# A change to a kernel

A Trainium2 kernel in Tile for eight cores. Each change is traced through the code before it is run; then its result is given, and at the end why.

## The inputs

From the reference program:

~~~python
D_MODEL = 1024
BATCH = 1
SEQ = 256
DEPTH = 1
DEC_BATCH = 1
DEC_SEQ = 512
PAST_LEN = 128
MIX_WIDTH = D_MODEL
HG_HEADS = 4
HG_KEY_DIM = 128
HG_VAL_DIM = (MIX_WIDTH // 2) // HG_HEADS
HG_FWIDTH = HG_HEADS * HG_KEY_DIM
HG_WIDTH = HG_HEADS * HG_VAL_DIM
HG_CHUNK = 64
DA_HEADS = 4
DA_QK_DIM = 64
DA_VAL_DIM = 2 * DA_QK_DIM
DA_QK_WIDTH = DA_HEADS * 2 * DA_QK_DIM
DA_WIDTH = DA_HEADS * DA_VAL_DIM
ROT_DIM = DA_QK_DIM // 4
ROPE_THETA = 500000.0
Q_BLOCK = 128
N_EXPERTS = 16
CAPACITY_FACTOR = 2
D_FF = 2816
NORM_EPS = 1e-6
IN_WIDTHS = (HG_FWIDTH, HG_FWIDTH, HG_FWIDTH, HG_WIDTH, HG_WIDTH, DA_QK_WIDTH, DA_QK_WIDTH, DA_WIDTH)
IN_WIDTH = HG_FWIDTH * 3 + HG_WIDTH * 2 + DA_QK_WIDTH * 2 + DA_WIDTH
kernel_name = "hymba_hgrn2_diffattn_ec_moe_encoder"
_drawn_inputs = setup_float32
def setup_float32(seed: int = 0) -> dict:
    key = jax.random.key(0)
    ks = jax.random.split(key, 20)
    def nrm(k, shape, scale):
        return jax.random.normal(k, shape, jnp.float32) * scale
    def gain(k, shape):
        return 1.0 + 0.02 * jax.random.normal(k, shape, jnp.float32)
    return {
        "x_prompt": nrm(ks[0], (BATCH, SEQ, D_MODEL), 1.0),
        "x_sample": nrm(ks[1], (DEC_BATCH, DEC_SEQ, D_MODEL), 1.0),
        "norm1_w": gain(ks[2], (DEPTH, D_MODEL)),
        "w_in": nrm(ks[3], (DEPTH, D_MODEL, IN_WIDTH), D_MODEL ** -0.5),
        "hg_lb_fwd": nrm(ks[4], (DEPTH + 1, HG_FWIDTH), 0.1),
        "hg_lb_bwd": nrm(ks[5], (DEPTH + 1, HG_FWIDTH), 0.1),
        "hg_norm_w": gain(ks[6], (DEPTH, HG_VAL_DIM)),
        "q_norm_w": gain(ks[7], (DEPTH, DA_QK_DIM)),
        "k_norm_w": gain(ks[8], (DEPTH, DA_QK_DIM)),
        "lambda_q1": nrm(ks[9], (DEPTH, DA_QK_DIM), 0.1),
        "lambda_k1": nrm(ks[10], (DEPTH, DA_QK_DIM), 0.1),
        "lambda_q2": nrm(ks[11], (DEPTH, DA_QK_DIM), 0.1),
        "lambda_k2": nrm(ks[12], (DEPTH, DA_QK_DIM), 0.1),
        "subln_w": gain(ks[13], (DEPTH, DA_VAL_DIM)),
        "w_out": nrm(ks[14], (DEPTH, MIX_WIDTH, D_MODEL), MIX_WIDTH ** -0.5),
        "norm2_w": gain(ks[15], (DEPTH, D_MODEL)),
        "router_w": nrm(ks[16], (DEPTH, D_MODEL, N_EXPERTS), D_MODEL ** -0.5),
        "w1": nrm(ks[17], (DEPTH, N_EXPERTS, D_MODEL, D_FF), D_MODEL ** -0.5),
        "w3": nrm(ks[18], (DEPTH, N_EXPERTS, D_MODEL, D_FF), D_MODEL ** -0.5),
        "w2": nrm(ks[19], (DEPTH, N_EXPERTS, D_FF, D_MODEL), D_FF ** -0.5),
    }
def setup_float32(seed=0):
    import zlib
    import numpy as np
    out = dict(_drawn_inputs(seed))
    spreads = {}
    factors = {'hg_lb_fwd': 8.0,
     'hg_lb_bwd': 8.0,
     'hg_norm_w': 4.407,
     'q_norm_w': 3.783,
     'k_norm_w': 4.399,
     'lambda_q1': 5.688,
     'lambda_k1': 8.0,
     'subln_w': 3.867,
     'norm2_w': 4.108,
     'lambda_q2': 7.163,
     'lambda_k2': 8.0}
    for name, (base, spread) in spreads.items():
        noise = np.random.default_rng([zlib.crc32(name.encode()), seed]).standard_normal(out[name].shape)
        drawn = base * np.exp(spread * noise) if base else spread * noise
        out[name] = __import__('jax').numpy.asarray(drawn.astype(out[name].dtype))
    for name, factor in factors.items():
        out[name] = (out[name] * factor).astype(out[name].dtype)
    return out
def setup_inputs():
    return {k: jnp.asarray(v).astype(jnp.bfloat16) for k, v in setup_float32(0).items()}
~~~

## The kernel

This version passes the check below. Parts that the changes do not touch are left out, as marked.

~~~python
import math
import numpy as np
import concourse.bass as bass
from concourse import mybir
from concourse.kernels.custom_comms.operand import get_peer_info
from concourse.libnrt import PhysicalAddress, logical_to_physical_core_id
BF = mybir.dt.bfloat16
F16 = mybir.dt.float16
F32 = mybir.dt.float32
U16 = mybir.dt.uint16
ALU = mybir.AluOpType
ACT = mybir.ActivationFunctionType
AX = mybir.AxisListType
RG = [list(range(8))]
NFLY = 3
HOLD1 = 19
HOLD2 = 29
WOUT_AT = 12
EPS = 1e-6
GRP = [(0, 256), (256, 512)]
def input_shard_spec():
    e = ("core_a", "core_b", "hbm")
    return {
        "w1": (None, e, None, None),
        "w3": (None, e, None, None),
        "w2": (None, e, None, None),
        "hg_lb_fwd": (None, e),
        "hg_lb_bwd": (None, e),
    }
def _consts():
    i = np.arange(128)
    ident = np.eye(128)
    blk = i[:, None] // 64 == i[None, :] // 64
    rot = np.zeros((128, 128))
    for o in (0, 64):
        for m in range(8):
            rot[o + m + 8, o + m] = -1.0
            rot[o + m, o + m + 8] = 1.0
    same = i[:, None] // 32 == i[None, :] // 32
    mf = same & (i[:, None] <= i[None, :])
    mb = same & (i[:, None] >= i[None, :])
    tri = i[:, None] < i[None, :]
    iota = np.tile(np.arange(64)[None, :], (128, 1))
    return np.concatenate([ident, blk, rot, mf, mb, tri, iota], 1).astype(np.int8)
def _rope():
    inv = 1.0 / (500000.0 ** (np.arange(0, 16, 2, dtype=np.float32) / np.float32(16)))
    ang = np.arange(512, dtype=np.float32)[None, :] * inv.astype(np.float32)[:, None]
    c = np.concatenate([np.cos(ang), np.cos(ang)], 0)
    s = np.concatenate([np.sin(ang), np.sin(ang)], 0)
    return np.concatenate([c, s], 1).astype(np.float32)
def kernel(tc, ins, outs):
    nc = tc.nc
    V, S, G, T, SP = nc.vector, nc.scalar, nc.gpsimd, nc.tensor, nc.sync
    SYNC = lambda: mybir.DependencyInfo(mybir.DependencyClass.Sync, mybir.DependencyReason.DATA)
    cst_d = nc.inline_tensor(_consts(), name="cst")
    rope_d = nc.inline_tensor(_rope(), name="rope")
    coef_d = nc.inline_tensor(np.array([[1, 0], [0, -1]] * 4, dtype=np.float32), name="coef")
    pid = SP.partition_id()
    x_in = [ins["x_prompt"][0], ins["x_sample"][0]]
    def xrows(t0, n):
        return x_in[0][t0:t0 + n, :] if t0 < 256 else x_in[1][t0 - 256:t0 - 256 + n, :]
    NOS = lambda: mybir.DependencyInfo(mybir.DependencyClass.NoSync, mybir.DependencyReason.DATA)
    after = lambda a, b: tc.add_manual_dep(a.ins, b.ins.name, NOS(), reason="order")
    SET6 = "natural_log_exp_and_others"
    K = 1024
    with tc.sbuf_pool(name="per", bufs=1) as per, tc.psum_pool(name="ps", bufs=8) as ps, \
            tc.sbuf_pool(name="ar", bufs=1) as ar:
        def P(shape, dt=F32):
            return ps.tile(shape, dt, tag="ps", name="ps")
        def A(name, shape, dt, kb):
            return ar.tile(shape, dt, name=name, tag=name, offset=int(kb * K))
        cst = per.tile([128, 832], F16, name="cst")
        cst8 = per.tile([128, 832], mybir.dt.int8, name="cst8")
        prm = per.tile([128, 24], BF, name="prm")
        prf = per.tile([128, 24], F32, name="prf")
        idf = per.tile([128, 128], F32, name="idf")
        idb = per.tile([128, 128], BF, name="idb")
        rwf = per.tile([128, 8, 16], F32, name="rwf")
        rw = per.tile([128, 8, 16], BF, name="rw")
        aff_all = per.tile([128, 6, 17], F32, name="aff_all")
        ident = cst[:, 0:128]
        tri16 = cst[:, 640:768]
        iota64 = cst[:, 768:832]
        ones16 = per.tile([128, 128], F16, name="ones16")
        onesn = per.tile([128, 128], BF, name="onesn")
        ls = per.tile([128, 8], F32, name="ls")
        def warm(n, prev):
            pw = P([128, 512])
            last = prev
            for _ in range(n):
                m = T.matmul(pw[:], lhsT=cst[:, 0:128], rhs=cst[:, 0:512], start=True, stop=True)
                if last is not None:
                    after(m, last)
                last = m
            return last
        ring = [4 * i for i in range(25)] + [140 + 4 * i for i in range(13)]
        NS = len(ring)
        order = list(range(WOUT_AT, WOUT_AT + 4)) + [i for i in range(NS) if not WOUT_AT <= i < WOUT_AT + 4]
        slots = ring + [ring[i] for i in order]
        wd = []
        for e in range(2):
            for c in range(11):
                for nm in ("w1", "w3"):
                    wd.append((nm, e, c, 0))
        for c in range(4):
            for e in range(2):
                for part in range(3):
                    wd.append(("w2", e, c, part))
        wd[WOUT_AT:WOUT_AT] = [("wo", q, 0, 0) for q in range(4)]
        wtiles = {}
        dmas = []
        wptr = [0]
        holds = []
        def load_w(upto):
            while wptr[0] < upto:
                k = wptr[0]
                wptr[0] += 1
                nm, e, c, part = wd[k]
                off = slots[k]
                if nm == "wo":
                    t = A(f"w{k}", [128, 2, 1024], BF, off)
                    src = ins["w_out"][0][256 * e:256 * e + 256, :].rearrange("(k p) c -> p k c", p=128)
                    dst = t[:]
                else:
                    t = A(f"w{k}", [128, 8, 256], BF, off)
                    if nm != "w2":
                        src = ins[nm][0, e][:, c * 256:(c + 1) * 256].rearrange("(kt p) c -> p kt c", p=128)
                        dst = t[:]
                    else:
                        n = 8 if part < 2 else 6
                        src = ins["w2"][0, e][part * 1024:part * 1024 + n * 128, c * 256:(c + 1) * 256].rearrange("(kt p) c -> p kt c", p=128)
                        dst = t[:, 0:n, :]
                d = SP.dma_start(out=dst, in_=src)
                for h0, trig in holds:
                    if k >= h0:
                        tc.add_manual_dep(d.ins, trig.ins.name, SYNC(), reason="after a send")
                if len(dmas) >= NFLY:
                    tc.add_manual_dep(d.ins, dmas[-NFLY].ins.name, SYNC(), reason="in flight")
                dmas.append(d)
                wtiles[wd[k]] = t
        xt = A("xt", [128, 6, 1024], BF, 104)
        win = A("win", [128, 8, 640], BF, 92)
        S.preload_act_table_set(SET6)
        sel = A("sel", [128, 672], BF, 194.5)
        pidg = G.partition_id()
        G.memset(sel[:], 0.0)
        SP.dma_start(out=xt[:, 0, :], in_=xrows(0, 128))
        SP.dma_start(out=cst8[:], in_=cst_d[:, :])
        nrm = per.tile([16, 128], BF, name="nrm")
        G.dma_start(out=nrm[0:8, :], in_=ins["norm1_w"][0].rearrange("(k p) -> k p", p=128))
        G.dma_start(out=nrm[8:16, :], in_=ins["norm2_w"][0].rearrange("(k p) -> k p", p=128))
        for j in range(1, 6):
            SP.dma_start(out=xt[:, j, :], in_=xrows(128 * j, 128))
        wsrc = ins["w_in"][0].rearrange("(kt p) c -> p kt c", p=128)
        for rr, nm in ((0, "hg_lb_fwd"), (64, "hg_lb_bwd")):
            for l in range(2):
                G.dma_start(out=prm[rr:rr + 64, 16 + l:17 + l], in_=ins[nm][l].rearrange("(p o) -> p o", o=1))
        G.dma_start(out=prm[0:64, 18:19], in_=ins["q_norm_w"][0].rearrange("(p o) -> p o", o=1))
        G.dma_start(out=prm[64:128, 18:19], in_=ins["k_norm_w"][0].rearrange("(p o) -> p o", o=1))
        blocks = [(512, 128), (1024, 192), (0, 0), (2048, 64), (2560, 256), (3072, 320)]
        for c0, w0 in blocks:
            SP.dma_start(out=win[:, :, w0:w0 + 64], in_=wsrc[:, :, bass.ds(pid * 64 + c0, 64)])
        for c0, w0 in [(1536, 384), (3584, 512)]:
            SP.dma_start(out=win[:, :, w0:w0 + 128], in_=wsrc[:, :, bass.ds((pid // 2) * 128 + c0, 128)])
        csT = A("csT", [128, 1024], F32, 184)
        cosT, sinT = csT[:, 0:512], csT[:, 512:1024]
        V.memset(cosT, 1.0)
        V.memset(sinT, 0.0)
        yo = [155.5 + 1.5 * i for i in range(8)]
        Y = {nm: A(nm, [128, 768], BF, yo[i]) for i, nm in enumerate(("K64", "Q64", "K32", "Q32", "Qd", "Kd"))}
        Sst = A("Sst", [128, 6, 128], F16, 172)
        attL = A("attL", [128, 6, 128], F16, 173.5)
        attB = A("attB", [128, 6, 128], F16, 176.5)
        qT = A("qT", [128, 768], F32, 181)
        snd = A("snd", [128, 8, 144], F16, 188)
        for nm in ("K64", "Q64", "K32", "Q32"):
            V.memset(Y[nm][:], 0.0)
        V.tensor_copy(cst[:], cst8[:])
        V.tensor_copy(idb[:], ident)
        G.tensor_copy(sel[:].rearrange("p (j w) -> p j w", w=112)[:, :, 0:16], idb[:, bass.ds(pidg * 16, 16)].unsqueeze(1).to_broadcast([128, 6, 16]))
        lamt = per.tile([64, 4], BF, name="lamt")
        for q, nm in enumerate(("lambda_q1", "lambda_k1", "lambda_q2", "lambda_k2")):
            G.dma_start(out=lamt[:, q:q + 1], in_=ins[nm][0].rearrange("(p o) -> p o", o=1))
        coef = per.tile([128, 2], F32, name="coef")
        G.dma_start(out=coef[:], in_=coef_d[bass.ds(pidg, 1), :].to_broadcast([128, 2]))
        for o in (0, 64):
            G.dma_start(out=csT[o:o + 16, :], in_=rope_d[:, :])
        G.dma_start(out=prm[:, 19:20], in_=ins["hg_norm_w"][0].rearrange("(p o) -> p o", o=1))
        G.dma_start(out=prm[:, 20:21], in_=ins["subln_w"][0].rearrange("(p o) -> p o", o=1))
        G.dma_start(out=rw[:], in_=ins["router_w"][0].rearrange("(p k) e -> p k e", k=8))
        G.dma_start(out=prm[:, 8:16], in_=ins["norm2_w"][0].rearrange("(p k) -> p k", k=8))
        xo = A("xo", [96, 1024], BF, 102)
        load_w(HOLD1)
        EE = mybir.EngineType
        ss = per.tile([128, 12], F32, name="ss")
        rstd = ss[:, 6:12]
        jka = A("jka", [128, 1024], BF, 128)
        jkv = A("jkv", [128, 1024], BF, 130)
        xs = A("xs", [128, 6, 1024], F16, 116)
        xT = A("xT", [128, 8, 768], F16, 80)
        f_, b_ = slice(0, 64), slice(64, 128)
        lb = per.tile([128, 8], F32, name="lb")
        qs = 128.0 ** -0.5
        lpr = per.tile([64, 2], F32, name="lpr")
        sgn = per.tile([128, 2], F32, name="sgn")
        qw = per.tile([128, 1], F32, name="qw")
        bqk = per.tile([128, 3, 6], F32, name="bqk")
        dec = per.tile([128, 6], F32, name="dec")
        dg = A("dg", [128, 6, 128], F16, 141)
        vv = A("vv", [128, 6, 256], F16, 167.5)
        mx = per.tile([128, 6], F32, name="mx")
        den = per.tile([128, 6], F32, name="den")
        c128 = lambda ap: ap.rearrange("c (b m) -> c b m", m=128)
        def to_send(dst_, c0, n):
            j0, j1 = c0 // 128, (c0 + n) // 128
            dst = dst_[:, :, 16 * j0:16 * j1]
            return dst.rearrange("c s (j p) -> c j s p", p=16)
        def tokv(ap):
            return ap.rearrange("c (j s p) -> c j s p", s=8, p=16)
        def proj(w0):
            res = [P([128, n]) for c0, n in GRP]
            for kt in range(8):
                for (c0, n), pp in zip(GRP, res):
                    T.matmul(pp[:], lhsT=win[:, kt, w0:w0 + 128], rhs=xT[:, kt, c0:c0 + n], start=kt == 0, stop=kt == 7)
            return res
        def proj1(w0, g):
            c0, n = GRP[g]
            pp = P([128, n])
            for kt in range(8):
                T.matmul(pp[:], lhsT=win[:, kt, w0:w0 + 128], rhs=xT[:, kt, c0:c0 + n], start=kt == 0, stop=kt == 7)
            return pp
        def values(j):
            pp = P([128, 2, 256])
            for i in range(2):
                for kt in range(8):
                    T.matmul(pp[:, i, :], lhsT=xT[:, kt, 128 * (j + i):128 * (j + i) + 128], rhs=win[:, kt, 384:640], start=kt == 0, stop=kt == 7)
            return pp
        with tc.manual_schedule(engines={EE.DVE, EE.Activation, EE.PE, EE.Pool}):
            V.memset(ls[:, 6:7], EPS)
            V.memset(ls[:, 7:8], 1.0)
            V.memset(sgn[0:64, 0:1], 1.0)
            V.memset(sgn[64:128, 0:1], -1.0)
# ... lines 243 to 250 left out
            def own_rows(js):
                for j in js:
                    for c in range(2):
                        T.matmul(pxo[c][:], lhsT=sel[:, 96 * j:96 * j + 96], rhs=xt[:, j, 512 * c:512 * c + 512], start=j == 0, stop=j == 5)
            own_rows(range(4))
            def sq(j):
                if j % 2 == 0:
                    S.activation(jka[:], xt[:, j, :], ACT.Square, accum_out=ss[:, j:j + 1])
                else:
                    V.scalar_tensor_tensor(jkv[:], xt[:, j, :], 1.0, xt[:, j, :], ALU.mult, ALU.mult, accum_out=ss[:, j:j + 1])
            def rs_(j):
                S.activation(rstd[:, j:j + 2], ss[:, j:j + 2], ACT.Ln, scale=1.0 / 1024.0, bias=ls[:, 6:7])
                S.activation(rstd[:, j:j + 2], rstd[:, j:j + 2], ACT.Exp, scale=-0.5)
            def xs_(j):
                for q in (j, j + 1):
                    V.tensor_scalar(xs[:, q, :], xt[:, q, :], rstd[:, q:q + 1], None, ALU.mult)
# ... lines 267 to 279 left out
            for jp, kts in ((0, range(6)), (2, range(6)), (4, range(6)), (0, (6, 7)), (2, (6, 7)), (4, (6, 7))):
                if jp == 2 and len(kts) == 6:
                    own_rows((4, 5))
                    for c in range(2):
                        S.activation(xo[:, 512 * c:512 * c + 512], pxo[c][:], ACT.Copy)
                for kt in kts:
                    for j in (jp, jp + 1):
                        T.transpose(pts[kt][:, 128 * j:128 * j + 128], xs[:, j, 128 * kt:128 * kt + 128], ident)
            for kt in range(8):
                if kt in (1, 4, 6):
                    S.activation(xT[:, kt, :], pts[kt][:], ACT.Copy, scale=prf[:, kt:kt + 1])
                else:
                    V.tensor_scalar(xT[:, kt, :], pts[kt][:], prf[:, kt:kt + 1], None, ALU.mult)
            V.tensor_copy(prf[:, 16:19], prm[:, 16:19])
            V.tensor_sub(lb[:, 0:1], prf[:, 17:18], prf[:, 16:17])
# ... lines 295 to 307 left out
            KK = A("KK", [128, 768], BF, 134.5)
            QQ = A("QQ", [128, 768], BF, 136)
# ... lines 310 to 332 left out
            S.activation(G2[:], Tf[:], ACT.Ln, scale=lb[:, 3:4], bias=lb[:, 4:5])
            pa.append(proj1(256, 1))
            sa = A("sa", [128, 768], BF, 122)
            ac = A("ac", [128, 768], F16, 116)
# ... lines 337 to 353 left out
            Z = Z2[:, 1:769]
# ... lines 355 to 359 left out
            for c0, n in GRP:
                pn.append(P([128, n]))
                T.matmul(pn[-1][:], lhsT=blkb[:], rhs=sa[:, c0:c0 + n], start=True, stop=True)
            pq.append(proj1(0, 1))
            for (c0, n), pp in zip(GRP, pn):
                S.activation(rq[:, c0:c0 + n], pp[:], ACT.Ln, bias=ls[:, 6:7])
# ... lines 366 to 379 left out
            def dlev(L, D, eng):
                nb = 768 // (2 * L)
                v3 = lambda t: t[:].rearrange("c (b h l) -> c b h l", h=2, l=L)
                R = Z.rearrange("c (b m) -> c b m", m=2 * L)[:, :, L:L + 1].to_broadcast([128, nb, L])
                Z3 = Z.rearrange("c (b h l) -> c b h l", h=2, l=L)
                eng.tensor_tensor(v3(D)[:, :, 0, :], R, Z3[:, :, 0, :], ALU.subtract)
                eng.tensor_tensor(v3(D)[:, :, 1, :], Z3[:, :, 1, :], R, ALU.subtract)
            def ymul(L, Wt, Y_, src, hf, eng=V):
                v3 = lambda t: t[:].rearrange("c (b h l) -> c b h l", h=2, l=L)
                eng.tensor_tensor(v3(Y_)[f_, :, hf, :], v3(src)[f_, :, hf, :], v3(Wt)[f_, :, hf, :], ALU.mult)
                eng.tensor_tensor(v3(Y_)[b_, :, 1 - hf, :], v3(src)[b_, :, 1 - hf, :], v3(Wt)[b_, :, 1 - hf, :], ALU.mult)
            D32 = A("D32", [128, 768], F32, 140.5)
            G.tensor_tensor(Dd[:].rearrange("c (b m) -> c b m", m=32), Z.rearrange("c (b m) -> c b m", m=32), r32, ALU.subtract)
# ... lines 393 to 405 left out
            for c0, n in GRP:
                pr.append(P([128, n]))
                T.matmul(pr[-1][:], lhsT=rotf[:], rhs=qn[:, c0:c0 + n], start=True, stop=True)
            for c0, n in GRP:
                G.tensor_tensor(qc[:, c0:c0 + n], qn[:, c0:c0 + n], cosT[:, 0:n], ALU.mult)
            G.tensor_tensor(c128(D2[:]), c128(Z), bqk[:, 1, :].unsqueeze(2).to_broadcast([128, 6, 128]), ALU.subtract)
            dlev(32, D32, V)
            V.tensor_scalar(Dd[:], Dd[:], 85.0, -85.0, ALU.min, ALU.max)
            S.activation(Wb_[2][:], D32[:], ACT.Exp)
            S.activation(vv[:, 0:2, :], pv0[:], ACT.Copy)
# ... lines 416 to 444 left out
            ymul(32, Wb_[2], Y["K32"], KK, 0, G)
            for i, rr in enumerate((f_, b_)):
                G.tensor_copy(snd[rr, :, 96:144].rearrange("c s (j p) -> c j s p", p=16), tokv(qs_[b_, 384 * i:384 * i + 384]))
            def pview(g):
                c0, n = GRP[g]
                po_ = 0 if c0 else 4096
                return pall[:, po_:po_ + n // 128 * n].rearrange("p (i n) -> p i n", n=n)
            def score_mm(j):
                c0, n = GRP[j > 1]
                pp = P([128, n])
                T.matmul(pp[:], lhsT=qT[:, 128 * j:128 * j + 128], rhs=kT[:, c0:c0 + n], start=True, stop=True)
                return pp
            def score_max(j, pp):
                V.tensor_reduce(mx[:, j:j + 1], pp[:], AX.X, ALU.max, negate=True)
                S.activation(pview(int(j > 1))[:, j - (2 if j > 1 else 0), :], pp[:], ACT.Exp, bias=mx[:, j:j + 1], accum_out=den[:, j:j + 1])
            def score_scale(j, eng=V):
                V.reciprocal(den[:, j:j + 1], den[:, j:j + 1])
                eng.tensor_scalar(dg[:, j, :], ident, den[:, j:j + 1], ls[:, 4:5], ALU.mult, ALU.mult)
            def att_tr(g, kt, eng):
                c0, n = GRP[g]
                nt = n // 128
                pr16 = pview(g)
                pt = P([128, n], F32)
                for i in range(nt):
                    T.matmul(pt[:, 128 * i:128 * i + 128], lhsT=pr16[:, i, 128 * kt:128 * kt + 128], rhs=dg[:, c0 // 128 + i, :], start=True, stop=True)
                if eng is S:
                    S.activation(pTs[g][:, kt, :], pt[:], ACT.Copy)
                else:
                    V.tensor_copy(pTs[g][:, kt, :], pt[:])
            pTs = [pall[:, 4096 + 512:4096 + 1024].rearrange("p (i n) -> p i n", n=256), pall[:, 2048:4096].rearrange("p (i n) -> p i n", n=512)]
            def att_out(g):
                c0, n = GRP[g]
                nt = n // 128
                po = P([128, n])
                for kt in range(nt):
                    m = T.matmul(po[:], lhsT=vv[:, c0 // 128 + kt, 128:256], rhs=pTs[g][:, kt, :], start=kt == 0, stop=kt == nt - 1)
                return m, S.activation(to_send(sdd, c0, n), tokv(po[:]), ACT.Copy)
            def gla_att(g):
# ... lines 483 to 498 left out
            def gla_out(g):
                c0, ncol = GRP[g]
                nn, n0 = ncol // 128, c0 // 128
                po = P([128, ncol])
                for i in range(nn):
                    n = n0 + i
                    cs = slice(128 * n, 128 * n + 128)
                    o_ = po[:, 128 * i:128 * i + 128]
                    T.matmul(o_, lhsT=Sst[:, n, :], rhs=QI[:, cs], start=True, stop=False)
                    T.matmul(o_, lhsT=vv[:, n, 0:128], rhs=attB[:, n, :], start=False, stop=False)
                    m = T.matmul(o_, lhsT=vv[:, n, 0:128], rhs=attL[:, n, :], start=False, stop=True)
                return S.activation(to_send(snd, c0, ncol), tokv(po[:]), ACT.Copy)
            p0, p1, p2, p3 = score_mm(0), score_mm(1), score_mm(2), score_mm(3)
            score_max(0, p0)
            score_max(1, p1)
            S.activation(Wb_[5][:], D1[:], ACT.Exp, scale=sgn[:, 0:1])
            G.tensor_tensor(QI[:], QQ[:], Wb_[5][:], ALU.mult)
# ... lines 516 to 526 left out
            U = {}
            for grp in ((2, 3, 4, 5), (0, 1)):
                pu = P([128, len(grp), 128])
                for i, n in enumerate(grp):
                    T.matmul(pu[:, i, :], lhsT=kd[:, n, :], rhs=vv[:, n, 0:128], start=True, stop=True)
                    U[n] = pu[:, i, :]
# ... lines 533 to 558 left out
            m_last, e_last = att_out(1)
            holds.append((wptr[0], e_last))
            V.tensor_copy(prf[:, 19:21], prm[:, 19:21])
            V.tensor_tensor(rwf[:], rw[:], prm[:, 8:16].unsqueeze(2).to_broadcast([128, 8, 16]), ALU.mult)
# ... lines 563 to 575 left out
        on = A("on", [128, 4, 96], F32, 125)
# ... lines 577 to 582 left out
        sw8 = per.tile([128, 2], F32, name="sw8")
        V.tensor_scalar(sw8[:, 0:1], prf[:, 20:21], 0.8, None, ALU.mult)
        V.tensor_copy(sw8[:, 1:2], prf[:, 19:20])
        sh = per.tile([96, 4], F32, name="sh")
        po2_ = [P([96, 512]), P([96, 512])]
        def outproj(half, prev):
            for c in range(2):
                for kt in range(4 * half, 4 * half + 4):
                    m = T.matmul(po2_[c][:], lhsT=cat[:, kt, :], rhs=wtiles[("wo", kt // 2, 0, 0)][:, kt % 2, 512 * c:512 * c + 512], start=kt == 0, stop=kt == 7)
                    if prev is not None:
                        after(m, prev)
        wl = warm(7, m_last)
        for k in range(2):
            src = (r5[:, :, 0, 0:96], r5[:, :, 1, 0:96]) if k == 0 else (rd[:, :, 0, :], rd[:, :, 1, :])
            V.tensor_tensor(oc[:, k], src[0], src[1], ALU.add)
            S.activation(o2[:, k], oc[:, k], ACT.Square)
            pp = P([128, 384])
            m = T.matmul(pp[:], lhsT=onesn[:], rhs=o2[:, k].rearrange("c h t -> c (h t)"), start=True, stop=True)
            after(m, wl)
            rk = ro[:, k].rearrange("c h t -> c (h t)")
            S.activation(rk, pp[:], ACT.Ln, bias=ls[:, 6:7] if k == 0 else ls[:, 5:6])
            S.activation(rk, rk, ACT.Exp, scale=-0.5)
            if k == 0:
                for d, rd_ in enumerate((f_, b_)):
                    for i, rs_ in enumerate((f_, b_)):
                        G.tensor_copy(gt[rd_, :, 48 * i:48 * i + 48], r5[rs_, :, d, 96:144])
                V.scalar_tensor_tensor(on[:], oc[:, 0], sw8[:, 1:2], ro[:, 0], ALU.mult, ALU.mult)
                V.tensor_tensor(cat[:, 0:4, :], on[:], gt[:], ALU.mult)
            else:
                V.scalar_tensor_tensor(cat[:, 4:8, :], oc[:, 1], sw8[:, 0:1], ro[:, 1], ALU.mult, ALU.mult)
        wl = warm(8, m)
# ... lines 614 to 618 left out
        af = per.tile([96, 17], F32, name="af")
# ... lines 620 to 623 left out
        for q in range(2):
# ... lines 625 to 627 left out
            if q == 0:
                S.activation(hT[:, 0:4, :], pt[:], ACT.Copy)
            else:
                V.tensor_copy(hT[:, 4:8, :], pt[:])
        pl = P([96, 16])
        for kt in range(8):
            m = T.matmul(pl[:], lhsT=hT[:, kt, :], rhs=rwf[:, kt, :], start=kt == 0, stop=kt == 7)
        wl = warm(13, m)
        lg = per.tile([96, 16], F32, name="lg")
# ... lines 637 to 642 left out
        idx = per.tile([128, 2], F32, name="idx")
        idxa = per.tile([128, 8, 2], F32, name="idxa")
# ... lines 645 to 647 left out
        i1 = cc.remote_dma_broadcast_einops(aff_all[:], af[:], remote_sem=s1_, repeat="R (j p) f -> S (R p) j f", sizes=dict(j=6, p=16))
        holds.append((HOLD2, cc.last_trigger))
        load_w(NS)
        i2 = cc.remote_dma_broadcast_einops(h_all[:], hs[:], remote_sem=s2_, repeat="R (j p) f -> S (R p) j f", sizes=dict(j=6, p=16))
        cc.wait_inc(s1_, i1, acquire=[aff_all[:]])
        cc.wait_inc(s2_, i2, acquire=[h_all[:]])
        xeT = A("xeT", [128, 8, 2, 96], BF, 116)
        hid = A("hid", [128, 2, 22, 96], BF, 119)
        Gu = A("Gu", [128, 6, 128], F16, 131.5)
        cj = [A(f"cj{i}", [128, 512], BF, 136 + i) for i in range(4)]
        ao = per.tile([128, 6, 2], F32, name="ao")
        V.tensor_copy(ao[:], aff_all[:, :, bass.ds(V.partition_id() * 2, 2)])
        nao = per.tile([128, 6, 2], F32, name="nao")
        V.tensor_scalar(nao[:], ao[:], -1.0, None, ALU.mult)
        cnt = per.tile([128, 6, 2], F32, name="cnt")
        for c0, n in GRP[::-1]:
            j0, nt = c0 // 128, n // 128
            for e in range(2):
# ... lines 666 to 669 left out
                for i in range(nt):
                    j = j0 + i
                    if e == 0:
                        V.tensor_scalar(cj[i % 2][:, 0:n], pp[:], ao[:, j, e:e + 1], 0.0, ALU.is_gt, ALU.add, accum_out=cnt[:, j, e:e + 1])
                    else:
                        sg_ = S.activation(cj[2 + i % 2][:, 0:n], pp[:], ACT.Sign, bias=nao[:, j, e:e + 1], accum_out=cnt[:, j, e:e + 1])
        mk = per.tile([128, 6, 2], F16, name="mk")
        for c0, n in GRP:
            j0, j1, cap = c0 // 128, (c0 + n) // 128, n // 8
            V.tensor_scalar(mk[:, j0:j1, 0], cnt[:, j0:j1, 0], cap - 0.5, None, ALU.is_lt)
            V.tensor_scalar(mk[:, j0:j1, 1], cnt[:, j0:j1, 1], 2.0 * cap - n, None, ALU.is_lt)
        presilu = S.preload_act_table_set("silu_and_others")
        after(presilu, sg_)
        wl = warm(7, m)
        psl = P([128, 6, 2])
        m = T.matmul(psl[:], lhsT=tri16, rhs=mk[:], start=True, stop=False, skip_group_check=True)
        after(m, wl)
        for jj, j1 in ((0, 2), (2, 6), (3, 6), (4, 6)):
            m = T.matmul(psl[:, jj + 1:j1, :], lhsT=ones16[:], rhs=mk[:, jj:jj + 1, :].to_broadcast([128, j1 - jj - 1, 2]), start=False, stop=jj == 4, skip_group_check=True)
        wl = warm(5, m)
        sl = per.tile([128, 6, 2], F32, name="sl")
        sl16 = per.tile([128, 6, 2], F16, name="sl16")
        V.scalar_tensor_tensor(sl[:], mk[:], -1000.0, psl[:], ALU.mult, ALU.add)
        V.tensor_scalar(sl16[:], sl[:], 1000.0, None, ALU.add)
        for j0, j1, w in ((2, 6, 64), (0, 2, 32)):
            gu = Gu[:, j0:j1, 0:2 * w].rearrange("p j (e w) -> p j e w", e=2)
            io = iota64[:, 0:w].unsqueeze(1).to_broadcast([128, 2, w])
            for j in range(j0, j1):
                V.tensor_tensor(gu[:, j - j0], io, sl16[:, j, :].unsqueeze(2).to_broadcast([128, 2, w]), ALU.is_equal)
        for dt in range(8):
            pp = P([128, 2, 96])
            for j in range(2, 6):
                m = T.matmul(pp[:, :, 0:64], lhsT=h_all[:, j, 128 * dt:128 * dt + 128], rhs=Gu[:, j, :].rearrange("p (e w) -> p e w", e=2), start=j == 2, stop=j == 5)
                after(m, wl)
            for j in range(2):
                T.matmul(pp[:, :, 64:96], lhsT=h_all[:, j, 128 * dt:128 * dt + 128], rhs=Gu[:, j, 0:64].rearrange("p (e w) -> p e w", e=2), start=j == 0, stop=j == 1)
            if dt % 2:
                after(S.activation(xeT[:, dt], pp[:], ACT.Copy, scale=prf[:, 8 + dt:9 + dt]), presilu)
            else:
                V.tensor_scalar(xeT[:, dt], pp[:], prf[:, 8 + dt:9 + dt], None, ALU.mult)
        tg = per.tile([128, 6, 3], F16, name="tg")
        toki = per.tile([128, 6], mybir.dt.int32, name="toki")
        G.iota(toki[:, 0:2], pattern=[[128, 2]], base=0, channel_multiplier=1)
        G.iota(toki[:, 2:6], pattern=[[128, 4]], base=0, channel_multiplier=1)
        G.tensor_copy(tg[:, :, 0:1], toki[:].unsqueeze(2))
        G.tensor_copy(tg[:, :, 1:3], ao[:])
        gp = per.tile([128, 2], F32, name="gp")
        gq = per.tile([96, 2], F32, name="gq")
        G.memset(idx[:], 0.0)
        def slot_info():
            pi = P([128, 2, 3])
            for j in range(2, 6):
                T.matmul(pi[:, 0, :], lhsT=Gu[:, j, :], rhs=tg[:, j, :], start=j == 2, stop=j == 5)
            for j in range(2):
                T.matmul(pi[0:64, 1, :], lhsT=Gu[:, j, 0:64], rhs=tg[:, j, :], start=j == 0, stop=j == 1)
            V.tensor_copy(idx[:, 0:1], pi[:, 0, 0:1])
            V.tensor_copy(idx[0:64, 1:2], pi[0:64, 1, 0:1])
            for e in range(2):
                V.tensor_copy(gp[64 * e:64 * e + 64, 0:1], pi[64 * e:64 * e + 64, 0, 1 + e:2 + e])
                V.tensor_copy(gp[32 * e:32 * e + 32, 1:2], pi[32 * e:32 * e + 32, 1, 1 + e:2 + e])
                V.tensor_copy(gq[0:64, e:e + 1], pi[64 * e:64 * e + 64, 0, 1 + e:2 + e])
                V.tensor_copy(gq[64:96, e:e + 1], pi[32 * e:32 * e + 32, 1, 1 + e:2 + e])
            i3 = cc.remote_dma_broadcast_einops(idxa[:], idx[:], remote_sem=s3_, repeat="R p e -> S p R e")
            cc.wait_inc(s3_, i3, acquire=[idxa[:]])
            cch.__exit__(None, None, None)
            io512 = A("io512", [128, 512], F16, 139)
            ioi = A("ioi", [128, 512], mybir.dt.int32, 133)
            G.iota(ioi[:], pattern=[[1, 512]], base=0, channel_multiplier=0)
            G.tensor_copy(io512[:], ioi[:])
            return io512
        fg = [(0, 4), (4, 4), (8, 4), (12, 4), (16, 4), (20, 2)]
        wpos = {d_: i for i, d_ in enumerate(wd)}
        for e in range(2):
            for f0, nf in fg:
                p1, p3 = P([128, nf, 96]), P([128, nf, 96])
                for i in range(nf):
                    f = f0 + i
                    for pq, nm in ((p1, "w1"), (p3, "w3")):
                        w = wtiles[(nm, e, f // 2, 0)]
                        for dt in range(8):
                            T.matmul(pq[:, i, :], lhsT=w[:, dt, 128 * (f % 2):128 * (f % 2) + 128], rhs=xeT[:, dt, e, :], start=dt == 0, stop=dt == 7)
                s1 = ar.tile([128, nf, 96], F32, name="s1", tag=f"s1{e}{f0}", offset=int((133 + 1.5 * (f0 // 4 % 2)) * K))
                S.activation(s1[:], p1[:], ACT.Silu)
                V.tensor_tensor(hid[:, e, f0:f0 + nf, :], s1[:], p3[:], ALU.mult)
                done = wpos[("w3", e, (f0 + nf - 1) // 2, 0)] + 1
                nfree = 4
                while nfree < len(order) and order[nfree] < done:
                    nfree += 1
                load_w(min(len(wd), NS + nfree))
                if e == 0 and f0 == 4:
                    io512 = slot_info()
        ohS = A("ohS", [128, 8, 512], F16, 184)
        ohP = A("ohP", [64, 8, 256], F16, 192.5)
        for r in range(8):
            V.tensor_scalar(ohS[:, r, :], io512[:], idxa[:, r, 0:1], None, ALU.is_equal)
            V.tensor_scalar(ohP[:, r, :], io512[0:64, 0:256], idxa[0:64, r, 1:2], None, ALU.is_equal)
        pidv = V.partition_id()
        fin = [A(f"fin{c}", [128, 6, 8, 32], BF, o) for c, o in enumerate((176, 179, 130, 136))]
        yas = [A(f"yas{c}", [128, 8, 32], F16, 100 + 0.5 * c) for c in range(4)]
        yap = [A(f"yap{c}", [64, 8, 32], F16, 102 + 0.5 * c) for c in range(4)]
        id16 = cst[:, 0:128]
        hres = A("hres", [128, 6, 4, 32], F16, 133)
        rinv = per.tile([128, 6], F32, name="rinv")
        V.reciprocal(rinv[:], aff_all[:, :, 16])
        for j in range(6):
            V.tensor_scalar(hres[:, j], h_all[:, j, :].rearrange("p (c r f) -> p c r f", c=4, r=8)[:, :, bass.ds(pidv, 1), :].rearrange("p c o f -> p c (o f)"), rinv[:, j:j + 1], None, ALU.mult)
        with tc.collective(replica_groups=RG, shared_outs=[t[:] for t in yas + yap + fin], sems=12) as cc:
            def down(c, e, yT):
                pp = [P([128, 96]), P([128, 96])]
                for p0, p1 in ((0, 8), (8, 16), (16, 22)):
                    for b in range(2):
                        for f in range(p0, p1):
                            w = wtiles[("w2", e, c, f // 8)]
                            T.matmul(pp[b][:], lhsT=w[:, f % 8, 128 * b:128 * b + 128], rhs=hid[:, e, f, :], start=f == 0, stop=f == 21)
                for b in range(2):
                    V.tensor_copy(yT[:, b, 64 * e:64 * e + 64], pp[b][:, 0:64])
                    S.activation(yT[:, b, 128 + 32 * e:160 + 32 * e], pp[b][:, 64:96], ACT.Copy)
            def down_rows(c, e, ys, yp):
                pp = [P([96, 128]), P([96, 128])]
                for p0, p1 in ((0, 8), (8, 16), (16, 22)):
                    for b in range(2):
                        for f in range(p0, p1):
                            w = wtiles[("w2", e, c, f // 8)]
                            T.matmul(pp[b][:], lhsT=hid[:, e, f, :], rhs=w[:, f % 8, 128 * b:128 * b + 128], start=f == 0, stop=f == 21)
                for b in range(2):
                    V.tensor_scalar(ys[64 * e:64 * e + 64, 4 * b:4 * b + 4].rearrange("p s f -> p (s f)"), pp[b][0:64, :], gq[0:64, e:e + 1], None, ALU.mult)
                    S.activation(yp[32 * e:32 * e + 32, 4 * b:4 * b + 4].rearrange("p s f -> p (s f)"), pp[b][64:96, :], ACT.Copy, scale=gq[64:96, e:e + 1])
            def y_tiles(c):
                return per.tile([128, 8, 32], F16, name=f"ys{c % 2}"), per.tile([64, 8, 32], F16, name=f"yp{c % 2}")
            def rows(yT, ys, yp):
                pt, pq = P([128, 256], F16), P([64, 256], F16)
                for b in range(2):
                    T.transpose(pt[:, 128 * b:128 * b + 128], yT[:, b, 0:128], id16)
                    T.transpose(pq[:, 128 * b:128 * b + 128], yT[:, b, 128:192], id16)
                V.tensor_scalar(ys[:].rearrange("p s f -> p (s f)"), pt[:], gp[:, 0:1], None, ALU.mult)
                S.activation(yp[:].rearrange("p s f -> p (s f)"), pq[:], ACT.Copy, scale=gp[0:64, 1:2])
            def send(c, ys, yp, sem, sem_p):
                inc = cc.remote_dma_broadcast_einops(yas[c][:], ys[:], remote_sem=sem, rearrange="R p S f -> S p R f")
                inp = cc.remote_dma_broadcast_einops(yap[c][:], yp[:], remote_sem=sem_p, rearrange="R p S f -> S p R f")
                if sem is sem_p:
                    cc.wait_inc(sem, inc + inp, acquire=[yas[c][:], yap[c][:]])
                else:
                    cc.wait_inc(sem, inc, acquire=[yas[c][:]])
                    cc.wait_inc(sem_p, inp, acquire=[yap[c][:]])
            def combine_p(c):
                pP = P([128, 2, 32])
                for j in range(2):
                    for r in range(8):
                        T.matmul(pP[:, j, :], lhsT=ohP[:, r, 128 * j:128 * j + 128], rhs=yap[c][:, r, :], start=r == 0, stop=r == 7)
                V.tensor_tensor(fin[c][:, 0:2, 0, :], pP[:], hres[:, 0:2, c, :], ALU.add)
            def combine_s(c, half=None):
                j0, j1 = (0, 4) if half is None else (2 * half, 2 * half + 2)
                pS = P([128, 4, 32])
                for j in range(j0, j1):
                    for r in range(8):
                        T.matmul(pS[:, j, :], lhsT=ohS[:, r, 128 * j:128 * j + 128], rhs=yas[c][:, r, :], start=r == 0, stop=r == 7)
                V.tensor_tensor(fin[c][:, 2 + j0:2 + j1, 0, :], pS[:, j0:j1], hres[:, 2 + j0:2 + j1, c, :], ALU.add)
            def gather(parts, first=None):
                for arm in tc.SwitchCoreId([EE.Pool, EE.SP], n=256):
                    rank = arm.logical % 8
                    at = lambda r: PhysicalAddress.from_phys(logical_to_physical_core_id(arm.logical - rank + r, arm.node_id_4), node_id=arm.node_id_4)
                    if first is not None:
                        first()
                    if rank == 0:
                        inc = sum(bin(get_peer_info(at(r), arm.pa).peer_dma_mask).count("1") for r in range(1, 8))
                        for c, j0, j1, sem in parts:
                            cc.wait_inc(sem, inc, acquire=[fin[c][:, j0:j1, 1:8, :]])
                        for c, j0, j1, _ in parts:
                            fv = fin[c][:].rearrange("p j r f -> p j (r f)")
                            for a, b, o in ((max(j0, 0), min(j1, 2), 0), (max(j0, 2), min(j1, 6), 1)):
                                if a < b:
                                    dst = outs[o][0].rearrange("(j p) d -> p j d", p=128)[:, a - 2 * o:b - 2 * o, 256 * c:256 * c + 256]
                                    SP.dma_start(out=dst, in_=fv[:, a:b, :])
                    else:
                        to = get_peer_info(arm.pa, at(0))
                        for c, j0, j1, sem in parts:
                            pieces = [([fin[c][:, j, 0, :]], [bass.Dst(fin[c][:, j, rank, :], rid=to.peer_routing_id, pnc=to.peer_pid, write_sem=sem.sem)]) for j in range(j0, j1)]
                            cc.remote_dma_fused([bass.RemoteDMATransfer(dma_engine_mask=to.peer_dma_mask, pieces=pieces)])
            for c in range(4):
                ys, yp = y_tiles(c)
                if c < 3:
                    yT = A(f"yT{c}", [128, 2, 192], F16, 116 + 0.75 * (c % 2))
                    down(c, 0, yT)
                else:
                    down_rows(c, 0, ys, yp)
                if c in (1, 2):
                    combine_p(c - 1)
                    combine_s(c - 1)
                if c < 3:
                    down(c, 1, yT)
                    rows(yT, ys, yp)
                if c < 2:
                    send(c, ys, yp, cc.sems[c], cc.sems[c])
                elif c == 2:
                    gather([(q, 0, 6, cc.sems[5 + q]) for q in (0, 1)])
                    send(c, ys, yp, cc.sems[c], cc.sems[c])
                else:
                    down_rows(c, 1, ys, yp)
                    combine_p(2)
                    gather([(2, 0, 2, cc.sems[7])], lambda: send(3, ys, yp, cc.sems[3], cc.sems[4]))
            combine_s(2)
            combine_s(3, 0)
            combine_s(3, 1)
            combine_p(3)
            gather([(2, 2, 6, cc.sems[8]), (3, 2, 4, cc.sems[9]), (3, 4, 6, cc.sems[10]), (3, 0, 2, cc.sems[11])])
~~~

## The check

Each version is built for the chip and then run in the instruction-level simulator with its race detector on. The run must end, and the outputs must be finite and agree with the reference within bounds. A version can fail by a data race, a semaphore race, a deadlock, NaN or inf, wrong values, a read of memory that it has not written, or a refusal by the build. The simulator fills memory that was never written with NaN and refuses most reads of bytes that still belong to an earlier tile. Tile gives a tile its slot at its first write; tiles of one tag take their slots in the order in which the code first writes them, while other ready work may be reordered; a deadlock over slots is found when the kernel is built. The race detector takes semaphore waits and drains, with what follows from them, as order. Queue order serves between TensorE's matmuls and transposes, except in the row-tile case below; on another engine it does not order a compute instruction's write after an earlier compute instruction's read, whatever the distance. It also counts as data races, when nothing orders them, two engines on one PSUM bank and 32-partition quadrant, reads included; two matmuls from different row tiles of one tiling mode into one bank and quadrant; and two Pool instructions in which different Q7 cores both read or both write the same 16 partitions, the cores being counted from each operand's start partition. A wait on an engine's compute instruction covers its earlier compute instructions. Most reads of SBUF or PSUM bytes last written under another tensor's name are refused, padding included.

## Change 1, to the kernel above

~~~diff
--- before.py
+++ after.py
@@ -16,6 +16,7 @@
 HOLD1 = 19
 HOLD2 = 29
 WOUT_AT = 12
+W2PART = [(0, 8), (8, 8), (16, 6), (19, 3)]
 EPS = 1e-6
 GRP = [(0, 256), (256, 512)]
 def input_shard_spec():
@@ -106,6 +107,7 @@
             for e in range(2):
                 for part in range(3):
                     wd.append(("w2", e, c, part))
+        wd.append(("w2", 1, 3, 3))
         wd[WOUT_AT:WOUT_AT] = [("wo", q, 0, 0) for q in range(4)]
         wtiles = {}
         dmas = []
@@ -122,14 +124,15 @@
                     src = ins["w_out"][0][256 * e:256 * e + 256, :].rearrange("(k p) c -> p k c", p=128)
                     dst = t[:]
                 else:
-                    t = A(f"w{k}", [128, 8, 256], BF, off)
+                    t = wtiles[("w2", e, c, 2)] if part == 3 else A(f"w{k}", [128, 8, 256], BF, off)
                     if nm != "w2":
                         src = ins[nm][0, e][:, c * 256:(c + 1) * 256].rearrange("(kt p) c -> p kt c", p=128)
                         dst = t[:]
                     else:
-                        n = 8 if part < 2 else 6
-                        src = ins["w2"][0, e][part * 1024:part * 1024 + n * 128, c * 256:(c + 1) * 256].rearrange("(kt p) c -> p kt c", p=128)
-                        dst = t[:, 0:n, :]
+                        f0, n = W2PART[part]
+                        n = 3 if (e, c, part) == (1, 3, 2) else n
+                        src = ins["w2"][0, e][f0 * 128:(f0 + n) * 128, c * 256:(c + 1) * 256].rearrange("(kt p) c -> p kt c", p=128)
+                        dst = t[:, f0 % 8:f0 % 8 + n, :]
                 d = SP.dma_start(out=dst, in_=src)
                 for h0, trig in holds:
                     if k >= h0:
@@ -786,10 +789,11 @@
                     S.activation(yT[:, b, 128 + 32 * e:160 + 32 * e], pp[b][:, 64:96], ACT.Copy)
             def down_rows(c, e, ys, yp):
                 pp = [P([96, 128]), P([96, 128])]
-                for p0, p1 in ((0, 8), (8, 16), (16, 22)):
+                for part, (p0, p1) in enumerate(((0, 8), (8, 16), (16, 19), (19, 22))):
+                    part = part if e else min(part, 2)
                     for b in range(2):
                         for f in range(p0, p1):
-                            w = wtiles[("w2", e, c, f // 8)]
+                            w = wtiles[("w2", e, c, part)]
                             T.matmul(pp[b][:], lhsT=hid[:, e, f, :], rhs=w[:, f % 8, 128 * b:128 * b + 128], start=f == 0, stop=f == 21)
                 for b in range(2):
                     V.tensor_scalar(ys[64 * e:64 * e + 64, 4 * b:4 * b + 4].rearrange("p s f -> p (s f)"), pp[b][0:64, :], gq[0:64, e:e + 1], None, ALU.mult)
~~~

### Trace

1. The diff, hunk by hunk.
 - Hunk 1: a new constant `W2PART`, four pairs of start block and count.
 - Hunk 2: one more entry `("w2", 1, 3, 3)` at the end of `wd`. This affects list lengths, slot indices and the number of SP loads.
 - Hunk 3: `load_w` takes an existing tile for part 3, and computes the source rows and destination columns of w2 from `W2PART`. It touches the tile of `("w2", 1, 3, 2)`, w2 in DRAM and the SP queue.
 - Hunk 4: `down_rows` walks four parts instead of three and picks the tile by part. It touches TensorE operands and the two `pp` PSUM tiles. No tag, semaphore or shape of a tile changes.

2. `W2PART` = (0,8), (8,8), (16,6), (19,3). For parts 0, 1 and 2 the old start was `part * 1024`, that is blocks 0, 8 and 16, with counts 8, 8 and 6. The first three pairs reproduce it. Part 3 covers blocks 19 to 21, and 22·128 = 2816 = D_FF, so the source stays in bounds.

3. Length of `wd`: 2·11·2 = 44, plus 4·2·3 = 24, plus 1 is 69, and the insertion of 4 `wo` entries gives 73. The append comes before the insertion at 12, so the new entry is k = 72 and ("w2",1,3,2) is k = 71. Does `off = slots[k]` still index? `ring` has 25 + 13 = 38 entries, so `slots` has 76 and index 72 exists. That offset is `ring[order[34]]` = `ring[34]` = 176, in KiB. A tile there would overlap `fin0` at 176, but the conditional expression calls `A` only when `part` is not 3, so nothing is allocated at 176 for it.

4. Does the conditional catch a wrong entry? The `wo` entries have e = q up to 3 and part 0, and go through the other branch. w1 and w3 entries have part 0. Only k = 72 has part 3. It looks up `wtiles[("w2", 1, 3, 2)]`, which `wtiles[wd[k]] = t` stored at k = 71, since `wptr` rises by one. No KeyError is possible.

5. Destination columns. Part 0: `t[:, 0:8]`; part 1: 8 % 8 = 0, so `0:8`; part 2 for other (e, c): 16 % 8 = 0, `0:6`. For k = 71, n = 3: rows 2048 to 2432 into `t[:, 0:3]`. For k = 72: 19 % 8 = 3, n = 3, rows 2432 to 2816 into `t[:, 3:6]`. Both sides of each DMA are [128, 3, 256]. The columns are disjoint and together equal the old `0:6`. Columns 6 and 7 remain unwritten, as they were.

6. Is k = 72 loaded at all? `load_w(min(len(wd), NS + nfree))`. The index of ("w3",1,c) is 4 + 22 + 2c + 1 = 27 + 2c, so `done` = 28 + 2c. For e = 1:
 - f0 = 0: c = 1, done = 30, `order[nfree] < 30` stops at nfree = 30, so upto = 68.
 - f0 = 4: c = 3, done = 34, nfree = 34, upto = 72, so k = 71 is traced here.
 - f0 = 8: c = 5, done = 38, nfree = 38, upto = min(73, 76) = 73, so k = 72 is traced here.
 - f0 = 20: nothing remains.
 Both loads are traced before `down_rows(3, 1, ...)`, which is their reader.

7. Slot of k = 71: `order[33]` = 33, `ring[33]` = 172, so 172 to 176 KiB. The earlier tile there is w33 = index 29 without `wo`, e = 1, 29 − 22 = 7, so w3 with c = 3. TensorE reads it at e = 1, f0 = 4, just before the load is traced. Could the k = 72 write land on w33 while those matmuls still read? k = 71 is the first write of the tile and carries the wait for the release of w33. k = 72 is on the same SP queue. The Trainium skill states under DMA that any semaphore wait happens on the issuing sequencer before dispatch, so a wait that SP met for k = 71 is also behind k = 72. If the scheduler placed k = 72 first, it would itself be the first write and would take the slot and the wait. Either order covers w33.

8. Are k = 71 and k = 72 ordered with each other? They need not be: they write columns 0:3 and 3:6, bytes 0–1535 and 1536–3071 of each partition's tile. The Trainium skill says that two DMAs through one engine are not ordered, so each matmul here must be ordered after the load that wrote its columns. The matmuls of f = 16..18 read columns 0..2, written by k = 71; f = 19..21 read columns 3..5, written by k = 72. Both are ordinary accesses of one tracked tile, so each read-after-write gets its semaphore wait. If tracking were coarser, the waits would only be broader.

9. In-flight chain: k = 72 takes a sync dependency on `dmas[-3]`, the DMA of k = 69, and on the triggers in `holds`, which are earlier sends. k = 69 uses slot 31, read by f0 = 4 at the latest. None of these depends on anything after k = 72, so no cycle forms. Does the new DMA block the final stores on SP? It needs only k = 69, the slot already claimed and finished triggers, so SP moves on.

10. Does any tile take 172 to 176 while w71 lives? `Sst` (172) and `attL` (173.5 to 175) belong to the attention phase, and w33 had already replaced them. `fin0` starts at 176, `fin1` at 179, `ohS` at 184, `ohP` at 192.5, and `s1`, `hres`, `fin2`, `fin3` lie below 140. No clash, and k = 71's tile name stays the last writer of both halves.

11. `down_rows` runs only for c = 3. With e = 0: enumerate gives parts 0, 1, 2, 3, and `min(part, 2)` gives 0, 1, 2, 2. The entries ("w2",0,3,0..2) exist, and k = 68 holds columns 0:6 with n = 6 because (0,3,2) is not the special case. With e = 1: parts 0, 1, 2, 3, all present. f = 16 gives `w[:, 0]`, f = 18 gives `w[:, 2]`, f = 19 gives `w[:, 3]`, f = 21 gives `w[:, 5]`. Each is the block of w2 that the old code read.

12. Accumulation. For b = 0 the sequence of f is 0..7, 8..15, 16..18, 19..21, and the same for b = 1. `start` is true only at f = 0 and `stop` only at f = 21. Two groups are open at once, in `pp[0]` and `pp[1]`. The Trainium skill says a `first_mm` clears the bits of its own bank, and the two P tiles are separate banks, so neither start disturbs the other. The matmul count stays 22 per b, and the addition order within each b is unchanged. Nothing moves numerically.

13. Other users of the lists: `wpos` gains one key, and `down` still uses `f // 8`, giving 0, 1 or 2, for c < 3, where part 2 is loaded with n = 6. `load_w(HOLD1)` and `load_w(NS)` stop well below 71. The left-out lines do not bear on the new entry as far as the printed uses go.

14. Weighing: the change splits the last weight load so that its first three blocks can be used earlier. The riskiest new access is the second DMA into the already claimed tile w71, with its matmuls at f = 19..21. It is closed by `dst = t[:, f0 % 8:f0 % 8 + n, :]`, disjoint from k = 71's columns, by the SP waits already met, and by the tracked read of the same tile. No index, space, order or value fault was found. The forecast is that the version passes.

Verdict before the run: it passes the check (chance of passing: 93 in 100).

### Result

The version passed the check.

## Why change 1 passed

A near version deadlocked:

~~~text
concourse.bass_interp.DeadlockException: Deadlock detected!
Tile fin0_1975 (needed by I-1996, InstRemoteDMABroadcastHostgenTriggerAnt from kernel.py::779) is waiting for a slot of tag 'fin0' (without tag= or offset=, a tile's tag is its name) of pool 'ar' (bufs=1); live tiles on the bytes of that tag's free slots: w72_1778.
Tile fin1_1976 (needed by I-1996, InstRemoteDMABroadcastHostgenTriggerAnt from kernel.py::779) is waiting for a slot of tag 'fin1' (without tag= or offset=, a tile's tag is its name) of pool 'ar' (bufs=1); live tiles on the bytes of that tag's free slots: w72_1778.
[cut]
~~~

From that version to this one:

~~~diff
--- before.py
+++ after.py
@@ -125,5 +125,5 @@
                     dst = t[:]
                 else:
-                    t = A(f"w{k}", [128, 8, 256], BF, off)
+                    t = wtiles[("w2", e, c, 2)] if part == 3 else A(f"w{k}", [128, 8, 256], BF, off)
                     if nm != "w2":
                         src = ins[nm][0, e][:, c * 256:(c + 1) * 256].rearrange("(kt p) c -> p kt c", p=128)
@@ -133,5 +133,5 @@
                         n = 3 if (e, c, part) == (1, 3, 2) else n
                         src = ins["w2"][0, e][f0 * 128:(f0 + n) * 128, c * 256:(c + 1) * 256].rearrange("(kt p) c -> p kt c", p=128)
-                        dst = t[:, 0:n, :]
+                        dst = t[:, f0 % 8:f0 % 8 + n, :]
                 d = SP.dma_start(out=dst, in_=src)
                 for h0, trig in holds:
@@ -795,5 +795,5 @@
                         for f in range(p0, p1):
                             w = wtiles[("w2", e, c, part)]
-                            T.matmul(pp[b][:], lhsT=hid[:, e, f, :], rhs=w[:, f - W2PART[part][0], 128 * b:128 * b + 128], start=f == 0, stop=f == 21)
+                            T.matmul(pp[b][:], lhsT=hid[:, e, f, :], rhs=w[:, f % 8, 128 * b:128 * b + 128], start=f == 0, stop=f == 21)
                 for b in range(2):
                     V.tensor_scalar(ys[64 * e:64 * e + 64, 4 * b:4 * b + 4].rearrange("p s f -> p (s f)"), pp[b][0:64, :], gq[0:64, e:e + 1], None, ALU.mult)
~~~

The easiest place to break was the home of the 73rd load, k = 72. `slots[72]` is `ring[order[34]]` = 176 KiB, and a `[128, 8, 256]` BF tile takes 4 KiB, so it would cover 176 to 180. `fin0` takes 176 to 179 and `fin1` 179 to 182.

The line that prevents this is `t = wtiles[("w2", e, c, 2)] if part == 3 else A(f"w{k}", ...)`. For k = 72 it returns the tile of k = 71 at 172 to 176, so nothing new is allocated over the `fin` tiles.

The near version called `A` for every entry. Its message names `fin0_1975` and `fin1_1976`, both needed by the broadcast trigger I-1996, with `w72_1778` live on their bytes. The collective is opened with all of `fin` in `shared_outs`, so the trigger needs those slots. But w72 is released only after its reader `down_rows(3, 1, ...)`, written after the first sends and the combines that need their data. The message places the trigger at line 779, which by the line numbers of the diffs is the `with tc.collective(...)` line, so it belongs to the opening of the collective and not to a call of `send`. That the sends wait behind it, and that those combines close the cycle, is likely; the message is cut. The rule is in the message: a slot is not given while a live tile holds its bytes. Tile found the cycle while building, so that version gave no program for a chip.

The trace in hindsight. The forecast was right. Step 3 decided it: it computed the offset 176, saw the clash with `fin0`, and saw that the conditional avoids the allocation. Recounted, 73 entries, 76 slots, offsets 176 and 172, `done` = 30, 34 and 38 and loads up to 68, 72 and 73 all hold. One detail of step 9 is false: it calls all the triggers in `holds` earlier sends, but `e_last` is the ScalarE copy that `att_out(1)` returns. It too comes before k = 72, so the step's conclusion stands.

Step 3 left out that such a tile also reaches 1 KiB into `fin1`, as the message shows. Steps 7 and 8 rest in part on how Tile tracks one tile written by two loads; the simulator pass settles that for this build only. Step 13 sets the left-out lines aside without seeing them.

To carry over. When an entry is appended to a list that also picks fixed offsets, compute the new entry's offset and size, and check them against tiles a later collective needs before the new tile's last reader.
